# A change to a kernel

A Trainium2 kernel in Tile. Each change is traced through the code before it is run; then its result is given, and at the end why.

## The inputs

From the reference program:

~~~python
D_MODEL = 1024
BATCH = 1
SEQ = 512
DEPTH = 2
DEC_BATCH = 8
DEC_SEQ = 16
PAST_LEN = 256
CHUNK = 64
N_PREV_CHUNKS = 8
WINDOW = N_PREV_CHUNKS * CHUNK
BAND = (N_PREV_CHUNKS + 1) * CHUNK
N_HEADS = 8
HEAD_DIM = 64
ATTN_W = N_HEADS * HEAD_DIM
CONV_W = 512
CONV_K = 3
REL_CLIP = 128
N_REL = 2 * REL_CLIP + 1
D_FF = 2816
EPS = 1e-6
NEG_INF = -1e30
IN_COLS = 3 * CONV_W + 3 * ATTN_W + 2 * D_MODEL
kernel_name = "hybrid_shortconv_chunkband_macaron_step"
_drawn_inputs = setup_inputs
def setup_inputs(seed: int = 0) -> dict:
    key = jax.random.key(seed)
    ks = jax.random.split(key, 24)
    f32 = jnp.float32
    kv_rows = min(WINDOW, PAST_LEN)
    def nrm(k, shape, scale):
        return jax.random.normal(k, shape, f32) * scale
    def gain(k, shape):
        return 1.0 + 0.02 * jax.random.normal(k, shape, f32)
    return {
        "x_prompt": nrm(ks[0], (BATCH, SEQ, D_MODEL), 1.0),
        "x_sample": nrm(ks[1], (DEC_BATCH, DEC_SEQ, D_MODEL), 1.0),
        "cache_k": nrm(ks[2], (DEPTH, DEC_BATCH, kv_rows, N_HEADS, HEAD_DIM), 1.0),
        "cache_v": nrm(ks[3], (DEPTH, DEC_BATCH, kv_rows, N_HEADS, HEAD_DIM), 1.0),
        "state_conv": nrm(ks[4], (DEPTH, DEC_BATCH, CONV_K - 1, CONV_W), 1.0),
        "norm_ffn1": gain(ks[5], (DEPTH, D_MODEL)),
        "w_ffn1_gu": nrm(ks[6], (DEPTH, D_MODEL, 2 * D_FF), D_MODEL ** -0.5),
        "w_ffn1_down": nrm(ks[7], (DEPTH, D_FF, D_MODEL), D_FF ** -0.5),
        "norm_mix": gain(ks[8], (DEPTH, D_MODEL)),
        "w_in": nrm(ks[9], (DEPTH, D_MODEL, IN_COLS), D_MODEL ** -0.5),
        "b_gate": nrm(ks[10], (DEPTH, 2 * D_MODEL), 0.02),
        "w_conv": nrm(ks[11], (DEPTH, CONV_K, CONV_W), CONV_K ** -0.5),
        "rel_bias": nrm(ks[12], (DEPTH, N_HEADS, N_REL), 0.1),
        "w_conv_out": nrm(ks[13], (DEPTH, CONV_W, D_MODEL), CONV_W ** -0.5),
        "w_attn_out": nrm(ks[14], (DEPTH, ATTN_W, D_MODEL), ATTN_W ** -0.5),
        "w_o": nrm(ks[15], (DEPTH, D_MODEL, D_MODEL), D_MODEL ** -0.5),
        "norm_ffn2": gain(ks[16], (DEPTH, D_MODEL)),
        "w_ffn2_gu": nrm(ks[17], (DEPTH, D_MODEL, 2 * D_FF), D_MODEL ** -0.5),
        "w_ffn2_down": nrm(ks[18], (DEPTH, D_FF, D_MODEL), D_FF ** -0.5),
        "norm_final": gain(ks[19], (D_MODEL,)),
    }
def setup_inputs(seed=0):
    import zlib
    import numpy as np
    out = dict(_drawn_inputs(seed))
    spreads = {}
    factors = {'norm_ffn1': 3.304,
     'b_gate': 29.241,
     'rel_bias': 20.466,
     'norm_ffn2': 5.412,
     'norm_final': 8.049}
    for name, (base, spread) in spreads.items():
        noise = np.random.default_rng([zlib.crc32(name.encode()), seed]).standard_normal(out[name].shape)
        drawn = base * np.exp(spread * noise) if base else spread * noise
        out[name] = __import__('jax').numpy.asarray(drawn.astype(out[name].dtype))
    for name, factor in factors.items():
        out[name] = (out[name] * factor).astype(out[name].dtype)
    return out
~~~

## The kernel

This version passes the check below. Parts that the changes do not touch are left out, as marked.

~~~python
from contextlib import ExitStack
import numpy as np
import concourse.bass as bass
import concourse.tile as tile
from concourse import mybir
from concourse._compat import with_exitstack
from concourse.masks import make_identity
F32 = mybir.dt.float32
F32R = mybir.dt.float32r
AF = mybir.ActivationFunctionType
ALU = mybir.AluOpType
PSUM = bass.MemoryType.PSUM
P = 128
HP = P // 2
D = 1024
L = 2
SEQ = 512
NB = 8
TS = 16
T = SEQ + NB * TS
HT = T // 2
# ... lines 22 to 25 left out
CW = 512
FF = 2816
KT = D // P
FT = FF // P
FH = FT // 2
CT = CW // P
CHUNK = 64
CLIP = 128
CH = 1024
EPS = 1e-6
NEG = -1e30
USEG = 2 + TS
NP = KT // 2
# ... lines 39 to 41 left out
FEAT = 2 * P
GROUPS = (T - FEAT) // P
# ... lines 44 to 48 left out
SEVEN = {"co": (4, 5, 6, 7), "ao": (2, 3, 4, 5)}
# ... lines 50 to 58 left out
def chunk_at(name, j):
    at = 0
# ... lines 61 to 64 left out
def by_seven(name, j):
    at, n = chunk_at(name, j)
    return n == 4 and at + n < FT
def ffn_order(name):
    chunks, plain = FFNS[name]
    out, held, j0 = [], [], 0
    for n in chunks:
        ms = list(range(KT)) if held else []
        step = max(2, -(-KT // n))
        for j in range(j0, j0 + n):
            out.append(("std" if j < plain else "gu", j))
            if ms and by_seven(name, held[0]):
                for _ in range((ROWS if n > 2 else (1, 1)).count(j - j0)):
                    out.append(("rows", (ms[:4], held)))
                    ms = ms[4:]
            elif ms:
                out.append(("down", [(m, held) for m in ms[:step]]))
                ms = ms[step:]
        held = list(range(j0, j0 + n))
# ... lines 84 to 87 left out
def mixer_order():
# ... lines 89 to 92 left out
    gates = [mix(("g", m), ("g", m + 1)) for m in range(0, 2 * KT, 2)]
# ... lines 94 to 106 left out
        held = 0
# ... lines 108 to 129 left out
        held = 0
# ... lines 131 to 147 left out
def trunk(ctx: ExitStack, tc: tile.TileContext, xin, wst, small, pbias, samplebias, kcache, vcache, gfin,
          yout, yrows, ko, vo, co):
    nc = tc.nc
    PE, DVE, ACT, POOL, SP = nc.tensor, nc.vector, nc.scalar, nc.gpsimd, nc.sync
# ... lines 152 to 154 left out
    wp = ctx.enter_context(tc.tile_pool(name="wp", bufs=3))
    tp = ctx.enter_context(tc.tile_pool(name="tp", bufs=4))
    sp = ctx.enter_context(tc.tile_pool(name="sp", bufs=2))
    ps = ExitStack()
    banks = {}
    def layout(name, pairs):
        ps.close()
        banks.clear()
        for tag, n in (("acc", 2 * pairs), ("pr", 4 - 4 * pairs), ("att", 4)):
# ... lines 164 to 166 left out
    ORDERED = {mybir.EngineType.PE, mybir.EngineType.DVE, mybir.EngineType.Activation}
    def acc(name):
        return banks["acc"].tile([P, 2, 512], F32, tag="acc", name=name)
# ... lines 170 to 173 left out
    def tmp(name):
        return tp.tile([P, UW], F32, tag="t", name=name)[:, :T]
    def split(hi, lo, src):
        ACT.copy(hi, src)
        DVE.tensor_tensor(out=lo, in0=src, in1=hi.bitcast(F32), op=ALU.subtract)
# ... lines 179 to 187 left out
    inner, at = set(), 0
    for kind, units in stages():
        n = sum(2 if z in ("gu", "mix") else 1 for z in units)
        if kind == "ffn":
            inner.update(range(at + MARGIN[0], at + n - MARGIN[1]))
        at += n
    raws, ready = [], []
    sums, pool, spool = {}, [None], [None]
    lent, lean, at = {}, set(), 0
    for name, (_, units) in zip([f"{k}{l}" for l in range(L) for k in "amb"], stages()):
        ns = []
        for z in units:
            if z == "gu":
                ns.append(at)
            at += 2 if z in ("gu", "mix") else 1
        if name in LEAN:
            lean.update(ns[slice(*LEAN[name])])
    def lend(n):
        z = lent[n] = pool[0].tile([P, 2, HT], F32, tag="cap", name=f"lent{n}", bufs=6).rearrange(
            "p a b -> p (a b)")[:, h1]
        POOL.dma_start(z, wst[n][:, h1])
        POOL.dma_start(z, wst[n + 1][:, h1], accum_op=ALU.add)
    def load(i):
        while len(raws) <= i:
            n = len(raws)
            if n in inner and n % 4 == 3:
                raw = pool[0].tile([P, CH], F32, tag="raw", name=f"raw{n}", bufs=1)
            else:
                raw = wp.tile([P, CH], F32, tag="raw", name=f"raw{n}", bufs=3)
            raws.append(raw)
            SP.dma_start(raw, wst[n])
        return raws[i]
    def add(out, a, b, op=ALU.add):
        DVE.tensor_tensor(out=out, in0=a, in1=b, op=op)
    h1, h2 = slice(0, CH // 2), slice(CH // 2, CH)
    whole = slice(0, CH)
    sources = {}
    def source(i):
        if i >= len(slabs):
            return None
        if i not in sources:
            kind, n, arg = slabs[i]
            ra = load(n)
# ... lines 231 to 236 stand in the diff
                if arg == 1 and kind == "gu":
                    if n + 2 in lean:
                        lend(n + 2)
                    st = sums[n] = pool[0].tile([P, CH], F32, tag="s65", name=f"s65_{n}", bufs=1)
                    add(st[:, h2], rb[:, h1], rb[:, h2])
                    add(st[:, h1], st[:, h2], ra[:, h1])
                    sources[i] = [(st, whole)]
                elif arg == 1:
                    flush()
                    st = sums[n] = spool[0].tile([P, CH // 2], F32, tag="s6", name=f"s6_{n}", bufs=1)
# ... lines 247 to 250 left out
                elif arg == 2:
                    if kind == "gu" and n not in lean:
                        add(ra[:, h1], ra[:, h1], rb[:, h1])
                    add(ra[:, h2], sums.pop(n)[:, h1], ra[:, h2])
                    sources[i] = [(lent.pop(n), h1), (ra, h2)] if n in lean else [(ra, whole)]
# ... lines 256 to 259 left out
    def prep(i):
# ... lines 261 to 264 left out
        hi = wp.tile([P, CH], F32R, tag="whi", name=f"whi{i}", bufs=3)
        lo = wp.tile([P, CH], F32R, tag="wlo", name=f"wlo{i}", bufs=3)
        ready.append((hi, lo))
        o = 0
        for src, c in parts:
            d = slice(o, o + c.stop - c.start)
# ... lines 271 to 273 left out
    def flush():
        for lo, src, hi in pending:
            DVE.tensor_tensor(out=lo, in0=src, in1=hi.bitcast(F32), op=ALU.subtract)
        pending.clear()
# ... lines 278 to 289 left out
    def ahead():
        source(len(ready))
# ... lines 292 to 299 left out
    class Tiles:
        def __init__(self):
            self.cur = None
            self.at = self.n = 0
        def take(self):
            if self.at == self.n:
                self.cur, (kind, _, width) = slab(hold[0])
                assert kind == "plain"
                self.at, self.n = 0, width // P
            j = self.at
            self.at += 1
            return tuple(c[:, j * P : (j + 1) * P] for c in self.cur)
    tiles = Tiles()
    def soon():
        return tc.high_priority(offset=300)
    def seed(ps, m, scale):
        ACT.activation(two(ps), halves(x[m]), AF.Copy, scale=scale)
    def multiply(ps, ws, xs, first, last, seeded=False):
# ... lines 318 to 323 left out
    def steps(ps, ops, at=(), seeded=False):
# ... lines 325 to 330 left out
    def product(ps, ops, at=(), seeded=False):
# ... lines 332 to 359 left out
            raws.append(wp.tile([P, CH], F32, tag="raw", name="raw0", bufs=3))
# ... lines 361 to 363 left out
    def norm(name, goff, ssum, keep):
# ... lines 365 to 381 left out
        st.caps, st.rr = (keep.tile([P, T], F32, name=f"{n}{name}") for n in ("caps", "rr"))
# ... lines 383 to 389 left out
    class Stats:
# ... lines 391 to 398 left out
        def column(self, out, parts, c, start=True, stop=True):
            for i, z in enumerate(parts):
                for o in range(0, P, 32):
                    t = c * P + o
                    if self.halved:
                        t = o // HP * z.shape[1] // 2 + c * HP + o % HP
                    PE.matmul(out[o : o + 32], z[:, t : t + 32], ones[:, 0:1],
                              start=start and i == 0, stop=stop and i == len(parts) - 1)
# ... lines 407 to 415 left out
        def rows(ps, turned):
# ... lines 417 to 425 left out
    def scaled(out, ps, rr):
        DVE.tensor_tensor(out=halves(out), in0=two(ps), in1=halves(rr), op=ALU.mult)
    class Expand(Stats):
# ... lines 429 to 436 left out
        def final(self, m, square=True, late=False):
# ... lines 438 to 452 left out
            B = O[:, 3:5] if odd else E[:, 0:3:2]
# ... lines 454 to 459 left out
            else:
# ... lines 461 to 470 left out
                def rest():
                    ACT.copy(hi[:, 0:3], O[:, 0:3])
                    self.late.append((lo[:, 0:3], O[:, 0:3], hi[:, 0:3]))
                    if end:
                        self.flush()
# ... lines 476 to 494 left out
            hi, lo = (self.fp.tile([P, 7, HT], F32R, name=f"x{i}{n}", tag=f"x{i}{kp}") for i in ("hi", "lo"))
            self.ops.append((hi, lo))
            if kp % 2 == 0:
                self.side = [hp.tile([P, T], F32R, tag=f"h{i}", name=f"x2{i}{n}") for i in ("hi", "lo")]
# ... lines 499 to 505 left out
        def mixed(self, kp):
            n = f"{self.name}_{kp}"
            hi, lo = self.ops[kp]
            (e1, e2), (o1, o2) = ([x[2 * kp + i][:, c] for c in (slice(0, HT), slice(HT, T))] for i in range(2))
            ge, go = (sm[:, self.goff + 2 * kp + i :][:, 0:1] for i in range(2))
            no = less1[:, 2 * kp + 1 : 2 * kp + 2]
            E = self.fp.tile([P, 3, HT], F32, name=f"xe{n}", tag="even", bufs=1)
            def minus(out, a, g, b):
                DVE.scalar_tensor_tensor(out=out, in0=a, scalar=g, in1=b, op0=ALU.mult, op1=ALU.subtract)
            ACT.activation(E[:, 2], e2, AF.Copy, scale=ge)
            minus(E[:, 1], e1, ge, E[:, 2])
            self.flush()
            ACT.copy(hi[:, XT5], E[:, 1])
            self.late.append((lo[:, XT5], E[:, 1], hi[:, XT5]))
            yield
            self.flush()
            O = self.fp.tile([P, 5, HT], F32, name=f"xo{n}", tag="odd", bufs=1)
            minus(O[:, XN6], o2, no, E[:, 1])
            minus(O[:, XT4], o1, no, O[:, XN6])
            minus(O[:, XT7], o2, go, E[:, 2])
            ACT.copy(hi[:, 0:3], O[:, 0:3])
            self.late.append((lo[:, 0:3], O[:, 0:3], hi[:, 0:3]))
            yield
# ... lines 529 to 540 left out
        def square(self, m):
            if m == 0:
                ACT.activation(self.ssum, x[0], AF.Square)
            else:
                self.sq = tmp(f"sq{self.name}_{m}")
                ACT.activation(self.sq, x[m], AF.Square)
        def add(self):
            if self.sq is not None:
                add(self.ssum, self.ssum, self.sq)
            self.sq = None
        def total(self, ps):
            self.sums([self.ssum], ps)
        def root(self):
# ... lines 554 to 561 left out
    def opening(fp, name, goff, n, pairs, tails):
# ... lines 563 to 565 left out
        whi, wlo = (wp.tile([P, CH], F32R, tag=f"w{t}", name=f"w{t}0", bufs=3) for t in ("hi", "lo"))
# ... lines 567 to 575 left out
        mixed = [z for kp in range(NP) for z in [ex.mixed(kp)] * 2]
        made = {2: (0, 1, 2), 3: (3,), 4: (4,), 5: (5, 6), 6: (7,)}
        us, gs, ps = [], [], []
        def out(i):
            j, up = divmod(i, 2)
            if not up:
                gs.append(tmp(f"g{name}_{j}"))
                if j:
                    scaled(gs[j], ps[i], ex.rho)
                    ACT.activation(gs[j], gs[j], AF.Silu)
                else:
                    ACT.copy(halves(gs[j]), two(ps[i]))
                return
            u = tmp(f"u{name}_{j}") if j > 1 else fp.tile([P, T], F32, tag="cap", name=f"u{name}_{j}", bufs=6)
            us.append(u)
            if j:
                scaled(u, ps[i], ex.rho)
                DVE.tensor_tensor(out=u, in0=u, in1=gs[j], op=ALU.mult)
            else:
                ACT.copy(halves(u), two(ps[i]))
# ... lines 596 to 599 left out
        at = {2: {4: begun}, 3: {1: lambda: ex.spread([att(f"nbc{name}_{a}")[:, :HT] for a in range(2)])}}
# ... lines 601 to 637 left out
        ex.rest = None
# ... lines 639 to 676 left out
    held = []
# ... lines 678 to 787 left out
        DVE.tensor_tensor(out=g[:, t1], in0=pa, in1=rho[:, t1], op=ALU.mult)
        ACT.activation(g, g, AF.Silu, scale=-1.0)
# ... lines 790 to 810 left out
    class Pair:
# ... lines 812 to 814 left out
        def product(self, n, u, g, hi, lo, held=None):
            if self.E is None:
# ... lines 817 to 819 left out
                at, kinds = slice(0, 2), (X11, XT5)
            else:
                z = self.O = self.fp.tile([P, 5, HT], F32, name=f"do{n}", tag="odd", bufs=1)
                DVE.tensor_tensor(out=z[:, 3:5], in0=halves(u), in1=halves(g), op=ALU.mult)
                at, kinds = slice(3, 5), (X21, X22)
# ... lines 825 to 839 left out
            hi, lo = (hp.tile([P, T], F32R, tag=f"h{i}", name=f"e{i}{n}") for i in ("hi", "lo"))
# ... lines 841 to 845 left out
        def odd(self, u):
            A, B = self.A, self.B
            hi, lo = (hp.tile([P, T], F32R, tag=f"h{i}", name=f"o{i}{self.name}") for i in ("hi", "lo"))
# ... lines 849 to 854 left out
        def mixed(self):
            hi, lo = (hp.tile([P, T], F32R, tag=f"h{i}", name=f"t{i}{self.name}") for i in ("hi", "lo"))
            ACT.copy(halves(hi), self.B)
            self.low(halves(lo), halves(hi), self.B)
            self.keep((XN6, XT7), hi, lo)
            hi, lo = (self.fp.tile([P, HT], F32R, tag=f"t4{i}{self.i}", name=f"t4{i}{self.name}", bufs=1)
                      for i in ("hi", "lo"))
            ACT.copy(hi, self.A[:, 1])
            self.low(lo, hi, self.A[:, 1])
            self.keep((XT4,), hi, lo)
# ... lines 865 to 870 left out
        def rest(self):
            E, O = self.E, self.O
            for o, a, b in ((XN6, E[:, 1], O[:, 4]), (XT4, O[:, XN6], O[:, 3])):
                DVE.scalar_tensor_tensor(out=O[:, o], in0=a, scalar=-1.0, in1=b,
                                         op0=ALU.mult, op1=ALU.subtract)
            DVE.tensor_tensor(out=O[:, XT7], in0=O[:, 4], in1=E[:, 2], op=ALU.subtract)
            yield
            hi, lo = (hp.tile([P, T], F32R, tag=f"h{i}", name=f"t{i}{self.name}") for i in ("hi", "lo"))
            ACT.copy(halves(hi), O[:, 1:3])
            yield
            self.low(halves(lo), halves(hi), O[:, 1:3])
            self.keep((XN6, XT7), hi, lo)
            yield
            hi, lo = (self.fp.tile([P, HT], F32R, tag=f"t4{i}{self.i}", name=f"t4{i}{self.name}", bufs=1)
                      for i in ("hi", "lo"))
            ACT.copy(hi, O[:, 0])
            yield
            self.low(lo, hi, O[:, 0])
            self.keep((XT4,), hi, lo)
            yield
# ... lines 891 to 895 left out
    def down_rows(fp, n, ms, pairs, tails, later):
        A, B = (acc(f"d{i}{n}") for i in "ab")
# ... lines 898 to 916 left out
        def stage(name, ps, scale=0.5):
# ... lines 918 to 927 left out
        def take(ps, r, cols, scale=0.5):
            for u in range(2):
                xs = x[ms[2 * u + r]][:, cols]
                DVE.scalar_tensor_tensor(out=xs, in0=ps[u], scalar=scale, in1=xs, op0=ALU.mult, op1=ALU.add)
# ... lines 932 to 968 left out
    def ffn(name, fp, ex, goff, after, end=False):
# ... lines 970 to 979 left out
        def seeded_down(name, a, js, nxt):
            for m, _ in a:
                end = m == KT - 1
                pd = acc(f"pd{name}_{js[0]}_{m}") if end else pds.pop(m)
                if m == 0:
                    ws = [[tiles.take() for _ in js] for i in range(2)]
# ... lines 986 to 1017 left out
        for what, a in ffn_order(name):
# ... lines 1019 to 1024 left out
            if what == "gu":
                pair = None
                if by_seven(name, a):
                    i, odd = divmod(a - chunk_at(name, a)[0], 2)
                    if not odd:
                        at = chunk_at(name, a)[0]
                        rows = at and by_seven(name, at - 1)
# ... lines 1032 to 1039 left out
            if what == "rows":
                ms, js = a
# ... lines 1042 to 1056 left out
            for m, js in a:
                if js[0] == last and m < 2 and first_two:
                    if m == 0:
                        two_pd = [acc(f"pd{name}_{js[0]}_{i}") for i in range(2)]
                        ws = [[tiles.take() for _ in js] for i in range(2)]
# ... lines 1062 to 1083 left out
    def mixer(l, after):
        with tc.tile_pool(name=f"yp{l}", bufs=1, reuse_waits="tile") as yp, \
             tc.tile_pool(name=f"op{l}", bufs=1, reuse_waits="tile") as op:
            yas = yp.tile([P, CT, T], F32, name=f"ya{l}")
            h, st, stats = norm(f"m{l}", O_GM + l * KT, yas[:, 0, :], yp)
            rr = st.rr
            ycp = [yp.tile([P, 2, T], F32, name=f"yc{l}_{c}") for c in range(CT // 2)]
            ycs = [z[:, i] for z in ycp for i in range(2)]
            spool[0] = op
            ops = Operands(l, op, h, ycs, [yas[:, c, :] for c in range(1, CT)])
            t1, t2 = slice(0, HT), slice(HT, T)
            cs = st.caps[:, t1], st.caps[:, t2], op.tile([P, HT], F32, name=f"c5{l}")
            gates = {}
            def sigmoid(g, m, scale=1.0):
                bg = O_BG + l * 2 * KT + m
                ACT.activation(g, g, AF.Sigmoid, bias=sm[:, bg : bg + 1], scale=scale)
            layout(f"a{l}", 0)
            with tc.tile_pool(name=f"mp{l}", bufs=2, reuse_waits="tile") as mp:
# ... lines 1102 to 1124 left out
                def gate_pair(m):
                    u, g = gates[m], gates[m + 1] = tmp(f"g{l}_{m}"), tmp(f"g{l}_{m + 1}")
                    def third():
                        DVE.tensor_tensor(out=u, in0=u, in1=rr, op=ALU.mult)
                    return both(f"g{m}", u, g, third, lambda: None)
                def others():
                    DVE.tensor_tensor(out=rr2, in0=rr, in1=rr, op=ALU.mult)
                    for c in range(0, CT, 2):
                        for i in range(c, c + 2):
                            yield from conv(l, i, pair, upper, cs[2], rr2, cn, ycs[i])
                        u, g = tmp(f"b{l}_{c}"), tmp(f"b{l}_{c + 1}")
                        def third():
                            DVE.tensor_tensor(out=u, in0=u, in1=rr, op=ALU.mult)
                            DVE.tensor_tensor(out=ycs[c], in0=ycs[c], in1=u, op=ALU.mult)
                        def last():
                            DVE.tensor_tensor(out=ycs[c + 1], in0=ycs[c + 1], in1=g, op=ALU.mult)
                        yield from both(f"b{c}", u, g, third, last)
                    POOL.dma_start(co[l], cn)
                    yield from gate_pair(0)
                with tc.manual_schedule(engines={mybir.EngineType.PE}):
                    attention(l, h, st, stats, ops, mp, yas, ycp, both, others())
            layout(f"g{l}", 1)
            with tc.tile_pool(name=f"gp{l}", bufs=1, reuse_waits="tile") as gp, \
                 tc.manual_schedule(engines=ORDERED):
                hold[0] = True
                mo = outputs(l, gp, ops.X, st, cs, ycp, yas, sigmoid, gates)
        ex = after()
        with tc.manual_schedule(engines=ORDERED):
            hold[0] = True
            for m in range(KT):
                po = acc(f"po{l}_{m}")
# ... lines 1156 to 1162 left out
    class Operands:
        def __init__(self, l, pool, h, first, second):
            self.l, self.h = l, h
            self.ts = [tuple(pool.tile([P, 3, HT], F32R, name=f"t{i}{l}_{kp}") for i in ("hi", "lo"))
                       for kp in range(NP)]
            self.a = [halves(z) for z in first]
            self.b = [halves(second[kp % len(second)]) for kp in range(NP)]
            t1, t2 = slice(0, HT), slice(HT, T)
# ... lines 1171 to 1177 left out
        def minus(self, out, a, s, b):
            DVE.scalar_tensor_tensor(out=out, in0=a, scalar=s, in1=b, op0=ALU.mult, op1=ALU.subtract)
        def parts(self, hi, lo, z):
            ACT.copy(hi, z)
            DVE.tensor_tensor(out=lo, in0=z, in1=hi.bitcast(F32), op=ALU.subtract)
        def early(self, kp):
            a, b = self.a[kp], self.b[kp]
            ge, _, no = self.gains(kp)
            ACT.activation(b[:, 1], x[2 * kp][:, HT:], AF.Copy, scale=ge)
# ... lines 1187 to 1196 left out
            self.parts(*(z[:, HT:] for z in self.h[2 * kp]), self.a[kp][:, 1])
    def outputs(l, gp, X, st, cs, ycp, yas, sigmoid, gates):
        rr, t1, t2 = st.rr, slice(0, HT), slice(HT, T)
        spare = [gp.tile([P, 2, T], F32, name=f"mm{l}_{i}") for i in range(2)]
        ycs = [z[:, i] for z in ycp for i in range(2)]
        mm = [spare[i // 2][:, i % 2] for i in range(CT)] + ycs
        stage = [halves(st.caps)] + [gp.tile([P, 2, HT], F32, name=f"rs{l}_{i}") for i in range(2)]
# ... lines 1204 to 1218 stand in the diff
            flush()
            block(pa, s1, 0, XN6, every, False, True)
# ... lines 1221 to 1251 stand in the diff
                then()
            g = gates[m]
            if m < KT:
                DVE.tensor_tensor(out=halves(mm[m]), in0=two(py), in1=halves(g), op=ALU.mult)
            else:
                DVE.tensor_tensor(out=halves(g), in0=two(py), in1=halves(g), op=ALU.mult)
                add(mm[m - KT], mm[m - KT], g)
            flush()
        yc, ya, mo = [], [], []
        more = []
        def take(y, name, srcs):
            for c, src in enumerate(srcs):
                y.append(parts(gp, f"y{c}", f"{name}{l}_{c}", src))
        def give(ms):
            for m in ms:
                mo.append(parts(hp, "h", f"m{l}_{m}", mm[m]))
        def mixed(z):
            z = z.rearrange("p c (a b) -> p (c a) b", a=2)
            e1, e2, o1, o2 = (z[:, i] for i in range(4))
            add(e1, e1, e2, ALU.subtract)
# ... lines 1272 to 1282 stand in the diff
            hi, lo = y[2 * i + (k in (X21, X22))]
            return tuple(z[:, t2 if k == X22 else t1] for z in (hi, lo))
        EXTRA = XT5, XT7, XT4, XN6
        def rows(name, y):
            n = f"{name}{l}"
            ms = SEVEN[name]
            gs = [gates[m + (KT if name == "ao" else 0)] for m in ms]
            A, B = (acc(f"r{i}{n}") for i in "ab")
# ... lines 1291 to 1293 left out
            def mul(ps, s, half, k, start):
                for u in range(2):
                    for i in range(2):
                        kp = half * NP + 2 * u + i
                        wh, wl = (z[:, kp * P : (kp + 1) * P] for z in s)
                        xh, xl = kind(y, i, k)
                        for j, (w, x_) in enumerate(((wh, xh), (wh, xl), (wl, xh))):
                            PE.matmul(ps[u], w, x_, start=start and i == 0 and j == 0,
                                      stop=i == 1 and j == 2, skip_group_check=True)
            def gated(r, src, t, scale=None):
                for u in range(2):
                    g = gs[2 * r + u][:, t]
                    out = mm[ms[2 * r + u]][:, t] if name == "co" else g
                    if scale is None:
                        DVE.tensor_tensor(out=out, in0=src[u], in1=g, op=ALU.mult)
# ... lines 1309 to 1321 stand in the diff
            add(s1, two(B), s1)
            w = slab(True)[0]
            flush()
            mul(a, w, 0, XN6, False)
            ACT.copy(s2, two(A))
            gated(0, [s1[:, u] for u in range(2)], t1)
            mul(c, w, 1, XT5, True)
# ... lines 1329 to 1334 left out
            ahead()
            gated(1, [s5[:, u] for u in range(2)], t2, -1.0)
            mul(c, w, 1, X22, False)
            for u in range(2):
                add(s2[:, u], c[u], s2[:, u])
            w = slab(True)[0]
            gated(0, [s2[:, u] for u in range(2)], t2)
# ... lines 1342 to 1365 stand in the diff
        return mo
    def attention(l, h, norms, stats, ops, mp, yas, ycp, both, others):
        rr = norms.rr
        npair = H // 2
        nt = T // P
        NQ = SEQ // P
        KS = PAST + TS
# ... lines 1373 to 1376 left out
        def qk(p):
            q = qa[p] = mp.tile([P, T], F32, name=f"q{l}_{p}", tag="q")
            k = ka[p] = mp.tile([P, T], F32, name=f"k{l}_{p}", tag="k")
            def queries():
                DVE.scalar_tensor_tensor(out=q, in0=q, scalar=HD ** -0.5, in1=rr, op0=ALU.mult, op1=ALU.mult)
                for e in range(2):
                    r = slice(e * HD, (e + 1) * HD)
# ... lines 1384 to 1389 left out
        def work():
            for p in range(1, npair):
                yield from qk(p)
            yield from others
        def fill(n):
            for _ in range(n):
                next(stream, None)
# ... lines 1397 to 1399 left out
        for c in range(KT // 2):
            wh, wl = chunk()
            for kk in range(2):
# ... lines 1403 to 1405 left out
                for t in range(nt):
                    for j, (w, xx) in enumerate(((wh, xh), (wh, xl), (wl, xh))):
                        PE.matmul(pv[t], xx[:, t * P : (t + 1) * P],
# ... lines 1409 to 1412 left out
        for t in (nt - 1, *range(nt - 1)):
            ACT.activation(vs[t], pv[t], AF.Copy, scale=rc[:, t : t + 1])
            POOL.dma_start(vo[l, t], vs[t])
        vnew = vs[NQ]
        for make, kp in ((ops.early, 0), (ops.early, 1), (ops.early, 2), (ops.late, 0), (ops.early, 3),
                         (ops.late, 1), (ops.late, 2), (ops.late, 3)):
            make(kp)
        for i, _ in enumerate(qk(0)):
            if i == 3:
                for kp in range(NP):
                    ops.t5(kp)
# ... lines 1424 to 1426 left out
        def scores(p):
            heads = [2 * p + e for e in range(2)]
            bias, ss, st = [], [], []
            for hh in heads:
                n = f"{l}_{hh}"
                bias.append(mp.tile([P, SEQ], F32, name=f"bias{n}", tag="bias"))
                POOL.dma_start(bias[-1], pbias[l, hh])
                POOL.memset(bias[-1][0:CHUNK, SEQ - CHUNK :], NEG)
                ss.append(mp.tile([P, offs[-1] + SEQ], F32, name=f"s{n}", tag="s") if p % 2
                          else ycp[hh % 2].rearrange("p a t -> p (a t)"))
                st.append(mp.tile([P, 2, NQ], F32, name=f"st{n}", tag="st", bufs=4))
            for rows in ((3,), (1,), (0, 2)):
                pss = [(pr if rows == (1,) else att)(f"pss{l}_{hh}_{rows[0]}") for hh in heads]
                spans, o = [], 0
                for i in rows:
                    spans.append((i, slice(o, o + (i + 1) * P)))
# ... lines 1443 to 1466 left out
        at = {j: sum(width[i] for i in order[:n]) for n, j in enumerate(order)}
        turned = {}
        def turn(p, first=None):
# ... lines 1470 to 1480 left out
            def take(copy, e, js, ps):
                n = sum(width[j] for j in js)
                with soon():
                    copy(pt[e][:, at[js[0]] : at[js[0]] + n], ps[:, :n])
# ... lines 1485 to 1537 left out
        held = {}
        def sscores(b):
# ... lines 1540 to 1548 left out
            rows = slice(b * TS, (b + 1) * TS)
            vn = mp.tile([P, SEQ], F32, name=f"vn{n}", tag="bias")[:, :AW]
# ... lines 1551 to 1618 left out
    def softmax(s, st, parts):
# ... lines 1620 to 1622 left out
        for i, (o, w) in enumerate(parts):
            ACT.activation(s[:, o : o + w], s[:, o : o + w], AF.Exp, bias=st[:, 0, i : i + 1],
                           accum_out=st[:, 1, i : i + 1])
        with soon():
            DVE.reciprocal(st[:, 1, :n], st[:, 1, :n])
    def conv(l, c, pair, upper, c5, rr2, cn, y):
        n = f"{l}_{c}"
        t1, t2 = slice(0, HT), slice(HT, T)
        ct = tmp(f"ct{n}")
# ... lines 1632 to 1634 left out
        first, half = upper(ct)
        def minus(out, a, b):
            DVE.scalar_tensor_tensor(out=out, in0=a, scalar=-1.0, in1=b, op0=ALU.mult, op1=ALU.mult)
        def third(pc):
            half(pc)
# ... lines 1640 to 1643 left out
        o = O_ST + (l * CT + c) * NB * 2
        POOL.tensor_copy(us[:, :, 0:2], sm[:, o : o + NB * 2].rearrange("p (b t) -> p b t", b=NB))
        yield from pair(f"cv{c}", first, lambda pa: add(y[:, t2], pa, c5), third,
# ... lines 1647 to 1649 left out
        wc = [sm[:, O_WC + (l * 3 + j) * CT + c :][:, 0:1] for j in range(3)]
        ACT.activation(y[:, :SEQ], u[:, 0:SEQ], AF.Copy, scale=wc[0])
        ACT.activation(samp(y), us[:, :, 0:TS], AF.Copy, scale=wc[0])
# ... lines 1653 to 1657 left out
    class Final:
        def __init__(self):
            self.st = Stats("f")
            self.ssum = pool[0].tile([P, FEAT], F32, tag="ssum", name="fsum", bufs=1)
            self.acc = sp.tile([P, 2 * GROUPS], F32, tag="facc", name="facc", bufs=1)
            self.root = sp.tile([P, 3 * GROUPS], F32, tag="froot", name="froot", bufs=1)
        def all(self, ops):
            ws = [slab(hold[0])[0] for _ in ops]
            flush()
            layout("e", 0)
            self.g = wp.tile([P, D], F32, tag="raw", name="gfin", bufs=3)
            SP.dma_start(self.g, gfin)
            rr = pool[0].tile([P, T], F32, tag="cap", name="frr", bufs=6)[:, :FEAT]
            st, nb = self.st, FEAT // P
            self.rows = [[pr(f"prow{i}{h}") for h in range(2)] for i in range(2)]
            self.y = [pool[0].tile([P, D], F32, tag="raw", name="yrow0", bufs=1)]
            self.y += [wp.tile([P, D], F32, tag="raw", name=f"yrow{i}", bufs=3) for i in range(1, GROUPS)]
            for m in range(KT):
                self.product(m, ops, ws)
                self.take(m)
                if m == 0:
                    ACT.activation(early, self.ssum[:, 0:1], AF.Sqrt)
            for i in range(2):
                self.turned(i)
            ps = att("npsf")[:, :nb]
            for b in range(nb):
                st.column(ps[:, b : b + 1], (self.ssum, self.sq), b)
            ACT.activation(st.s[:, :nb], ps, AF.Sqrt, bias=epst[:, 0:1], scale=1.0 / D)
# ... lines 1686 to 1705 stand in the diff
                for j, (w, z) in enumerate(((wh, xh), (wh, xl), (wl, xh))):
                    PE.matmul(self.pd, w[:, m * P : (m + 1) * P], z[:, :FEAT], start=k == 0 and j == 0,
                              stop=k == len(ops) - 1 and j == 2)
        def take(self, m):
            xm = x[m][:, :FEAT]
            add(xm, self.pd, xm)
            if m > 1:
                add(self.ssum, self.ssum, self.sq)
            self.sq = self.ssum if m == 0 else tmp(f"sqf{m}")[:, :FEAT]
            ACT.activation(self.sq, xm, AF.Square)
        def turned(self, i):
            c = slice(FEAT + i * P, FEAT + (i + 1) * P)
            for m in range(KT):
                h, o = divmod(m, KT // 2)
                PE.matmul(self.rows[i][h][:, o * P : (o + 1) * P], x[m][:, c], ident, is_transpose=True,
# ... lines 1721 to 1747 stand in the diff
                                     in1=rr, op0=ALU.mult, op1=ALU.mult)
            SP.dma_start(yout[:, k], z)
    fp = ExitStack()
    def open_pool(name):
        pool[0] = fp.enter_context(tc.tile_pool(name=name, bufs=1, reuse_waits="tile"))
    layout("f", 1)
    for l in range(L):
# ... lines 1755 to 1773 left out
def _stream(i):
    def chunks(tiles):
        if not tiles:
            return np.zeros((0, P, CH), np.float32)
        t = np.concatenate([z.reshape(-1, P, P) for z in tiles])
        t = np.concatenate([t, np.zeros((-len(t) % 8, P, P), t.dtype)])
        return t.reshape(-1, 8, P, P).transpose(0, 2, 1, 3).reshape(-1, P, CH)
    out = []
    for l in range(L):
        def ffn(name, gu, down):
# ... lines 1784 to 1786 left out
            for what, a in ffn_order(name):
# ... lines 1788 to 1797 left out
                elif what == "rows":
                    parts.append(chunks(held))
                    held = []
                    ms, js = a
                    parts.append(chunks([d[m][js[0] + o : js[-1] + 1 : 2] for r in range(2)
                                         for o in range(2) for m in ms[r::2]]))
# ... lines 1804 to 1812 left out
        rows = {"q": q, "k": k, "B": _cols(B), "C": _cols(C), "V": _cols(V), "g": _cols(g),
                "co": _cols(i["w_conv_out"][l]), "ao": _cols(i["w_attn_out"][l]), "o": _cols(i["w_o"][l])}
        held = []
        for what, m in mixer_order():
            if what == "v":
                out.append(v.reshape(KT // 2, 2, P, AW).transpose(0, 2, 1, 3).reshape(-1, P, CH))
            elif what == "mix":
                out.append(chunks(held))
                held = []
                out.append(chunks([rows[name][a][o::2] for name, a in m for o in range(2)]))
            elif what == "rows":
                out.append(chunks(held))
                held = []
                name, ms = m
# ... lines 1827 to 1859 left out
def kernel(**inputs):
# ... lines 1861 to 1864 left out
    for name, a in _layout(inputs).items():
        a = np.ascontiguousarray(a)
        arrays[f"in_{name}"] = a
        args.append(nc.dram_tensor(f"in_{name}", a.shape, mybir.dt.from_np(a.dtype), kind="ExternalInput").ap())
    for name, shape in _OUTS.items():
        args.append(nc.dram_tensor(f"out_{name}", shape, F32, kind="ExternalOutput").ap())
# ... lines 1871 to 1889 left out
~~~

## The check

Each version is built for the chip and then run in the instruction-level simulator with its race detector on. The run must end, and the outputs must be finite and agree with the reference within bounds. A version can fail by a data race, a semaphore race, a deadlock, NaN or inf, wrong values, a read of memory that it has not written, or a refusal by the build. The simulator fills memory that was never written with NaN and refuses most reads of bytes that still belong to an earlier tile. Tile gives a tile its slot at its first write; tiles of one tag take their slots in the order in which the code first writes them, while other ready work may be reordered; a deadlock over slots is found when the kernel is built.

## Change 1, to the kernel above

~~~diff
--- before.py
+++ after.py
@@ -231,6 +231,8 @@
             if kind == "plain":
                 sources[i] = [(ra, slice(0, arg))]
             elif arg == 0:
+                if n in lean and n not in lent:
+                    lend(n)
                 sources[i] = [(ra, whole)]
             else:
                 rb = load(n + 1)
@@ -1204,15 +1206,22 @@
         X11, X21, X22, XN6, XT5, XT7, XT4 = (X[i] for i in ("11", "21", "22", "N6", "T5", "T7", "T4"))
         c1, u2, c5 = cs
         every = range(NP)
-        def gate_pair(m, then=None):
+        lates = []
+        def due():
+            for f in lates:
+                f()
+            lates.clear()
+        def gate_pair(m, at):
             n = f"{l}_{m}"
             pa, pb, pc = (att(f"q{i}{n}")[:, :HT] for i in "abc")
             u, g = gates[m], gates[m + 1] = tmp(f"g{n}"), tmp(f"g{n}_1")
             s0 = quiet()
             block(pa, s0, 0, X11, every, True, True)
             ACT.copy(c1, pa)
+            due()
             prep(used[0] + 1)
             flush()
+            at[0]()
             block(pb, s0, 1, X21, every, True, True)
             add(u[:, t1], pb, c1)
             s1 = slab(True)[0]
@@ -1221,31 +1230,32 @@
             ACT.copy(u2, pa)
             block(pc, s1, 1, XT5, every, True, True)
             ACT.copy(c5, pc)
+            at[1]()
             s2 = slab(True)[0]
             block(pa, s2, 0, XT7, every, False, True)
             add(g[:, t2], pa, c5)
             DVE.tensor_tensor(out=g[:, t2], in0=g[:, t2], in1=rr[:, t2], op=ALU.mult)
             flush()
             ahead()
-            if then:
-                then()
+            at[2]()
             block(pc, s2, 1, X22, every, False, True)
             add(u[:, t2], pc, u2)
             s3 = slab(True)[0]
             DVE.tensor_tensor(out=u, in0=u, in1=rr, op=ALU.mult)
-            sigmoid(u, m)
+            lates.append(lambda: sigmoid(u, m))
             if m == 2:
                 for i in range(2):
                     sigmoid(gates[i], i)
             block(pa, s3, 0, XT4, every, False, True)
             DVE.tensor_tensor(out=g[:, t1], in0=pa, in1=rr[:, t1], op=ALU.mult)
-            sigmoid(g, m + 1, -1.0)
+            lates.append(lambda: sigmoid(g, m + 1, -1.0))
             flush()
         def parts(pool, tag, name, src):
             hi, lo = (pool.tile([P, T], F32R, tag=f"{tag}{i}", name=f"{name}{i}") for i in ("hi", "lo"))
             split(hi, lo, src)
             return hi, lo
         def out(m, y, then=None):
+            due()
             py = acc(f"py{l}_{m}")
             product(py, y)
             if then:
@@ -1272,11 +1282,14 @@
             add(e2, o2, e2, ALU.subtract)
             for out, a in ((o2, e1), (o1, o2)):
                 DVE.scalar_tensor_tensor(out=out, in0=a, scalar=-1.0, in1=out, op0=ALU.mult, op1=ALU.subtract)
+            yield
             i = len(more) % 2
             hi, lo = (gp.tile([P, 4, HT], F32R, tag=f"x{i}{p}", name=f"x{p}{l}_{len(more)}") for p in ("hi", "lo"))
             ACT.copy(hi, z)
             more.append((hi, lo))
-            return lambda: DVE.tensor_tensor(out=lo, in0=z, in1=hi.bitcast(F32), op=ALU.subtract)
+            yield
+            DVE.tensor_tensor(out=lo, in0=z, in1=hi.bitcast(F32), op=ALU.subtract)
+            yield
         def kind(y, i, k):
             if k in EXTRA:
                 return tuple(z[:, EXTRA.index(k)] for z in more[i - 2])
@@ -1309,13 +1322,10 @@
                     else:
                         DVE.scalar_tensor_tensor(out=out, in0=src[u], scalar=scale, in1=g,
                                                  op0=ALU.mult, op1=ALU.mult)
-            def total(r):
-                if name == "ao":
-                    for u in range(2):
-                        add(mm[ms[2 * r + u]], mm[ms[2 * r + u]], gs[2 * r + u])
             w = quiet()
             mul(a, w, 0, X11, True)
             ACT.copy(s1, two(A))
+            due()
             prep(used[0] + 1)
             flush()
             mul(b, w, 1, X21, True)
@@ -1342,24 +1352,26 @@
             mul(a, w, 0, XT4, False)
             flush()
             gated(1, a, t1, -1.0)
-            total(0)
-            total(1)
-        lo = []
-        gate_pair(2, lambda: take(yc, "yc", ycs))
-        out(0, yc, lambda: lo.append(mixed(ycp[0])))
-        out(1, yc, lambda: (lo[0](), lo.append(mixed(ycp[1]))))
-        out(2, yc, lambda: lo[1]())
-        out(3, yc)
-        gate_pair(4)
-        gate_pair(6)
+        def total(r):
+            for m in SEVEN["ao"][2 * r : 2 * r + 2]:
+                add(mm[m], mm[m], gates[KT + m])
+        def beside(m, z):
+            z = mixed(z)
+            gate_pair(m, [lambda: next(z)] * 3)
+        none = lambda: None
+        gate_pair(2, [none, none, lambda: take(yc, "yc", ycs)])
+        for m in range(4):
+            out(m, yc)
+        beside(4, ycp[0])
+        beside(6, ycp[1])
         rows("co", yc)
-        gate_pair(8, lambda: take(ya, "ya", [yas[:, c, :] for c in range(CT)]))
-        out(8, ya, lambda: lo.append(mixed(yas[:, 0:2])))
-        out(9, ya, lambda: (lo[2](), lo.append(mixed(yas[:, 2:4]))))
-        gate_pair(10, lambda: lo[3]())
-        gate_pair(12)
+        gate_pair(8, [none, none, lambda: take(ya, "ya", [yas[:, c, :] for c in range(CT)])])
+        out(8, ya)
+        out(9, ya)
+        beside(10, yas[:, 0:2])
+        beside(12, yas[:, 2:4])
         rows("ao", ya)
-        gate_pair(14)
+        gate_pair(14, [none, lambda: total(0), lambda: total(1)])
         out(14, ya, lambda: give(range(3)))
         out(15, ya, lambda: give(range(3, 6)))
         give(range(6, KT))
@@ -1686,20 +1698,41 @@
             DVE.reciprocal(st.r[:, :nb], st.s[:, :nb])
             st.turn(self.ssum, st.r[:, :nb])
             self.half(0, 0, ops, ws)
+            self.ahead(0)
+            self.square(0, 0)
+            self.part(0)
             self.half(0, 1, ops, ws)
+            self.square(0, 1)
             st.spread([att(f"nbcf{i}")[:, : FEAT // 2] for i in range(2)], self.ssum, rr)
             self.rows.append([att(f"prow2{h}") for h in range(2)])
             self.turned(2)
-            for k in range(4):
+            self.out(0, rr)
+            self.inverse(0)
+            self.scaled(0, 1)
+            self.rest(0)
+            for k in range(1, 4):
                 self.out(k, rr)
             self.half(1, 0, ops, ws)
+            self.square(1, 0)
+            self.part(1)
+            self.half(1, 1, ops, ws)
+            self.square(1, 1)
             for k in range(4, 6):
                 self.out(k, rr)
-            self.half(1, 1, ops, ws)
+            self.inverse(1)
+            for h in range(2):
+                self.scaled(1, h)
+            self.half(2, 0, ops, ws)
+            self.square(2, 0)
+            self.ahead(2)
+            self.part(2)
+            self.half(2, 1, ops, ws)
+            self.square(2, 1)
             for k in range(6, KT):
                 self.out(k, rr)
-            for h in range(2):
-                self.half(2, h, ops, ws)
+            self.inverse(2)
+            self.scaled(2, 1, 2)
+            self.rest(2, 2)
         def product(self, m, ops, ws):
             self.pd = att(f"pdf{m}")[:, :FEAT]
             for k, ((xh, xl), (wh, wl)) in enumerate(zip(ops, ws)):
@@ -1721,27 +1754,40 @@
                           start=o == 0, stop=False, skip_group_check=True)
         def half(self, i, h, ops, ws):
             tokens = slice(FEAT + i * P, FEAT + (i + 1) * P)
-            c = slice(h * CH // 2, (h + 1) * CH // 2)
-            ps, y = self.rows[i][h], self.y[i]
+            c = slice(h * D // 2, (h + 1) * D // 2)
             for k, ((xh, xl), (wh, wl)) in enumerate(zip(ops, ws)):
                 for j, (z, w) in enumerate(((xh, wh), (xl, wh), (xh, wl))):
-                    PE.matmul(ps, z[:, tokens], w[:, c], start=False,
+                    PE.matmul(self.rows[i][h], z[:, tokens], w[:, c], start=False,
                               stop=k == len(ops) - 1 and j == 2, skip_group_check=True)
-            s = self.acc[:, 2 * i + h :][:, 0:1]
-            part, root, r = (self.root[:, 3 * i + o :][:, 0:1] for o in range(3))
-            ACT.activation(tmp(f"sqr{i}{h}")[:, : CH // 2], ps, AF.Square, accum_out=s)
-            if h == 0:
-                DVE.tensor_tensor(out=y[:, c], in0=ps, in1=self.g[:, c], op=ALU.mult)
-                DVE.tensor_scalar(out=part, in0=s, scalar1=1.0 / D, scalar2=EPS, op0=ALU.mult, op1=ALU.add)
-                return
-            ACT.activation(root, s, AF.Sqrt, bias=part, scale=1.0 / D)
-            DVE.reciprocal(r, root)
-            DVE.scalar_tensor_tensor(out=y[:, c], in0=ps, scalar=r, in1=self.g[:, c],
-                                     op0=ALU.mult, op1=ALU.mult)
-            SP.dma_start(yrows[i][:, c], y[:, c])
-            c = slice(0, CH // 2)
-            ACT.activation(y[:, c], y[:, c], AF.Copy, scale=r)
-            ACT.dma_start(yrows[i][:, c], y[:, c])
+        def column(self, i, o):
+            return self.root[:, 3 * i + o :][:, 0:1]
+        def square(self, i, h):
+            ACT.activation(tmp(f"sqr{i}{h}")[:, : D // 2], self.rows[i][h], AF.Square,
+                           accum_out=self.acc[:, 2 * i + h :][:, 0:1])
+        def part(self, i):
+            DVE.tensor_scalar(out=self.column(i, 0), in0=self.acc[:, 2 * i :][:, 0:1], scalar1=1.0 / D,
+                              scalar2=EPS, op0=ALU.mult, op1=ALU.add)
+        def inverse(self, i):
+            ACT.activation(self.column(i, 1), self.acc[:, 2 * i + 1 :][:, 0:1], AF.Sqrt,
+                           bias=self.column(i, 0), scale=1.0 / D)
+            DVE.reciprocal(self.column(i, 2), self.column(i, 1))
+        def ahead(self, i):
+            c = slice(0, D // 2)
+            DVE.tensor_tensor(out=self.y[i][:, c], in0=self.rows[i][0], in1=self.g[:, c], op=ALU.mult)
+        def scaled(self, i, h, n=1):
+            w = D // 2 // n
+            for o in range(n):
+                c = slice(h * D // 2 + o * w, h * D // 2 + (o + 1) * w)
+                DVE.scalar_tensor_tensor(out=self.y[i][:, c], in0=self.rows[i][h][:, o * w : (o + 1) * w],
+                                         scalar=self.column(i, 2), in1=self.g[:, c],
+                                         op0=ALU.mult, op1=ALU.mult)
+                SP.dma_start(yrows[i][:, c], self.y[i][:, c])
+        def rest(self, i, n=1):
+            w = D // 2 // n
+            for o in range(n):
+                c = slice(o * w, (o + 1) * w)
+                ACT.activation(self.y[i][:, c], self.y[i][:, c], AF.Copy, scale=self.column(i, 2))
+                (ACT if o == n - 1 and i else SP).dma_start(yrows[i][:, c], self.y[i][:, c])
         def out(self, k, rr):
             z = x[k][:, :FEAT]
             DVE.scalar_tensor_tensor(out=z, in0=z, scalar=sm[:, O_GF + k : O_GF + k + 1],
~~~

### Trace

1. Hunks in order.
- `source`: for `arg == 0`, `lend(n)` is called when `n` is lean and not lent. It touches pool tag "cap" (bufs=6) and `lent`.
- `gate_pair`: takes a list `at` of three callables. Both new sigmoids go into `lates`, and `due()` runs them later on ACT. It touches the tag "t" tiles `u`, `g`.
- `out`: calls `due()` first.
- `mixed`: becomes a generator with three yields. Tags x0/x1 hi/lo in `gp`.
- `rows`: `due()` after `ACT.copy(s1, two(A))`. The inner `total` and its two calls are gone.
- Sequence: a new outer `total(r)`, a new `beside`, and `total(0)`, `total(1)` passed as `at[1]`, `at[2]` of `gate_pair(14, ...)`.
- `Final.all` and `half`: the tail of `half` is split into `square`, `part`, `inverse`, `ahead`, `scaled`, `rest`. Touches `acc`, `root`, `y`, PSUM `rows`, `yrows`.

2. Lend. Does the new line lend twice or need another slot? The old code did `lent.pop(n)` for every lean `n` at `arg == 2`, and the only filler was `lend(n + 2)` in the earlier unit's `arg == 1`. For that pop to succeed in the passing kernel, each lean `n` had to be lent already. The slabs run in order and `sources` memoises each one, so `n not in lent` is false at `arg == 0`. The definition of `LEAN` is left out but not altered. The added call stays dormant.

3. Deferred sigmoids: is each gate finished before its reader?
- Pair 2 is drained at the top of `out(0)`. Gates 0 and 1 are still done inside pair 2.
- Pair 4 is drained in pair 6 after `ACT.copy(c1, pa)`, and pair 6 in `rows("co")` after the s1 copy. That is ahead of the first `gated(0, ...)`.
- Pair 8 is drained in `out(8)`, pair 10 in pair 12, pair 12 in `rows("ao")`, pair 14 in `out(14)`.
- Each lambda closes over the `u`, `g`, `m` of its own call, so late binding picks no wrong tile.
Nothing is left in `lates` at the end, and every drain is traced before its consumer.

4. Generator `mixed`. `beside(4, ycp[0])` calls `next` three times. Trip one does the subtractions and scalings in place and stops at yield one. Trip two writes `hi` and appends to `more`. Trip three writes `lo` and stops at yield three. No StopIteration arises. The in-place change to `ycp[0]` follows `take(yc, ...)` in pair 2, which split the values out. `mm[4..7]` alias `ycs`, and they are first written in `rows("co")`, after both `lo` results. In pairs 10 and 12, `more` has lengths 2 and 3, so `i` is 0 and 1. Those x tags were last read in `rows("co")`, which precedes them. `kind` indexes `more[i - 2]`, the last two entries. These orders hold.

5. Tag "t" slots. `tp` is opened with `bufs=4`, and `tmp` uses `tp.tile([P, UW], F32, tag="t", name=name)` with no override. How many gates are alive at each `tmp` first write?
- Pair 2: gates 0, 1 live and 2, 3 added, making four.
- `out(0..3)` reads 0..3. Pair 4 takes two and pair 6 two, holding 4, 5, 6, 7.
- `rows("co")` reads 4..7 in `gated`, writing into `mm`. All four are released.
- Pair 8 gives 8, 9, and `out(8)`, `out(9)` read them. Pair 10 gives 10, 11 and pair 12 gives 12, 13.
- `rows("ao")` has `SEVEN["ao"] = (2, 3, 4, 5)` with `KT` = 8, so its gates are 10, 11, 12, 13. For "ao" the output of `gated` is `g` itself, so the products sit in those four tiles and must be read again.

6. Who reads them again? The removed inner `total(0)` and `total(1)` did so at the end of `rows`, before pair 14. The new reader is `add(mm[m], mm[m], gates[KT + m])`: `total(0)` reads gates 10 and 11, `total(1)` reads 12 and 13. At entry to `gate_pair(14, ...)` all four slots are therefore held, each with a reader not yet traced.

7. Walk of pair 14 on DVE. `at[0]` is `none`. Next is `add(u[:, t1], pb, c1)`, the first write of `g{l}_14`, which needs a "t" slot. After it come `s1 = slab(True)[0]`, `flush()`, the XN6 block, `ACT.copy(u2, pa)`, the XT5 block, `ACT.copy(c5, pc)`, and only then `at[1]()`, which is `total(0)`. Could the scheduler lift `total(0)` above the first write? `outputs` is called inside `tc.manual_schedule(engines=ORDERED)`, and `ORDERED` contains `mybir.EngineType.DVE`; both adds are DVE instructions, so they keep the written order. The u add waits for the release of one of gates 10..13. The earliest release is behind `total(0)`, which stands later in the same ordered DVE stream. That is a cycle.

8. Could another slot be free? The left-out lines of `rows` could only allocate more "t" tiles, never release gates before their last reader. `tmp` gives no other pool. The first write of `u` falls between `at[0]` and `at[1]`, and the hunks together with the two printed lines between them are contiguous there. This happens for l = 0 already.

9. Final, briefly. `GROUPS` = 3, so `acc` has 6 columns and `root` 9; `3 * 2 + 2` = 8 is inside. For i = 0: both squares, `part(0)` after column 0 of `acc`, then `inverse`, `scaled(0, 1)`, `rest(0)` over the half filled by `ahead(0)`. For i = 1: `scaled` for h = 0 and 1 covers both halves, so no `ahead` is needed. For i = 2: `ahead(2)`, then `scaled(2, 1, 2)` in widths of 256 and `rest(2, 2)`. Each DVE operation takes one PSUM tensor, plus `g` in SBUF and an SBUF column as scalar, which suits the one-PSUM-input limit in the Trainium skill's PSUM page. The DMAs issue from SP and ACT. No fault appears here.

10. Weighing. The values, generators and final rows look sound. The deferred `total` leaves four live tiles in a four-slot tag while a fifth is first written ahead of the only releasing reader, on an ordered engine. This holds on every schedule and is met when slots are assigned at build, before any value is computed. The forecast is a deadlock over tag "t" in `gate_pair(14)` of layer 0.

Verdict before the run: it deadlocks (chance of passing: 4 in 100).

### Result

The version deadlocked.

~~~text
DeadlockException: Deadlock detected!
Tile g0_14_8572 (needed by I-8604, InstTensorTensor from kernel.py::221) is waiting for a slot of tag 't' of pool 'tp' (bufs=4); all of that tag's slots are held by g0_10_1_8172, g0_10_8171, g0_12_1_8305, g0_12_8304.
Tile raw115_8695 (needed by I-8696, InstDMACopy from kernel.py::218) is waiting for a slot of tag 'raw' of pool 'wp' (bufs=3); all of that tag's slots are held by raw112_8525, raw113_8637, raw114_8657.
If the tiles on a line above must be live at the same time, raise bufs= for their tag or give some of them another tag.
  line 1917, in kernel: with tile.TileContext(nc) as tc:
~~~

## Trying a fix

Steps 5 to 8 found this. `g0_14` is `u` of pair 14 in layer 0, and its first write is the waiting add; `g0_10`, `g0_10_1`, `g0_12` and `g0_12_1` are gates 10 to 13. The `raw115` line likely follows from that stalled DVE add. A pair of gates must be released before `u` is written.

~~~diff
--- before.py
+++ after.py
@@ -1372,5 +1372,5 @@
         beside(12, yas[:, 2:4])
         rows("ao", ya)
-        gate_pair(14, [none, lambda: total(0), lambda: total(1)])
+        gate_pair(14, [lambda: total(0), none, lambda: total(1)])
         out(14, ya, lambda: give(range(3)))
         out(15, ya, lambda: give(range(3, 6)))
~~~

`at[0]()` precedes `add(u[:, t1], pb, c1)`, so `total(0)` is written first on DVE and releases gates 10 and 11. Those two slots serve `u` and `g`, and `total(1)` later releases gates 12 and 13, still before `out(14)` reads the sums. No tile is added, and `due()` in `rows("ao")` has already drained every sigmoid needed. The remaining risk is a second fault behind this one, such as in the weight stream or the rearranged `Final`, which looks sound. Chance of passing: 88 in 100.

The patched version passed the check.

The run confirms that the slot deadlock is gone; the patched version was not run on a chip. The patch cures the fault. It gives up only `total(0)`'s later place, after `ACT.copy(c5, pc)`; before pair 14 would also do. The cause's "A pair of gates must be released" is too strict: `u` needs one slot. The forecast's "before `out(14)` reads the sums" holds in its order but is loose: of the sums, `out(14)` reads only `mm[2]`, from `total(0)`, while `total(1)`'s sums go to `give(range(3, 6))` in `out(15)`.

## Why change 1 failed

A tile takes its slot at its first write, and an ordered engine cannot bring a later reader forward to free one. The first part comes from the check's text, the second from `tc.manual_schedule(engines=ORDERED)` in the code. Before the change, `rows` ended with both calls of `total`, so every gate it had rewritten was read before pair 14 wrote a new tile.

On a chip. The build stops while the instructions are being ordered, so no program exists and nothing reaches a chip.

The trace in hindsight. The forecast before the first run was right. Step 7 decided it, with steps 5 and 6 supplying the count.

Step 9 is false in "Each DVE operation takes one PSUM tensor": `scaled` and `ahead` take one each, while `part` and the `DVE.reciprocal` in `inverse` have their operands in SBUF and take none. `ahead` also has no scalar column. The legality conclusion survives.

Step 2 rested on the left-out slab order and `LEAN`, and step 8 on unseen lines of `rows`. The message settles step 8. The patched version keeps the deferred sigmoids, the `mixed` generator, the extra `lend` condition and the new final rows, and its pass supports them together, though no run tested any of them alone or showed whether the added `lend` call ever runs.

To carry over. When a tile's last reader is moved later in an ordered engine's stream, count the live tiles of its tag at each first write that now precedes that reader, and compare with `bufs`.
